# A change to a kernel

A Trainium2 kernel in raw Bass. Each change is traced through the code before it is run; then its result is given, and at the end why.

## The inputs

From the reference program:

~~~python
D_MODEL = 1024
BATCH = 1
SEQ = 1024
DEPTH = 1
DEC_BATCH = 1
DEC_SEQ = 64
PAST_LEN = 512
CHUNK = 64
D_MIX = D_MODEL
D_SSM = D_MIX // 2
D_CONV = D_MIX - D_SSM
SSM_GROUP = 16
N_SSM_GROUPS = D_SSM // SSM_GROUP
SSM_STATE = 64
CONV_WIDTH = 3
CONV_HEADS = 8
D_PROJ = D_SSM + 3 * D_CONV
N_EXPERTS = 64
TOP_K = 6
N_EXPERT_GROUPS = 8
TOPK_GROUPS = 4
D_EXPERT = 256
D_SHARED = D_EXPERT
ROUTED_SCALE = 2.5
MOE_BLOCK = 128
DEEPNORM_ALPHA = (2.0 * DEPTH) ** 0.25
DEEPNORM_BETA = (8.0 * DEPTH) ** -0.25
LN_EPS = 1e-5
RMS_EPS = 1e-6
kernel_name = 'hybrid_s5_shortconv_moe_stream'
~~~

The reference program's inputs, by name, type and shape:

~~~text
x_prompt: float32 [1, 1024, 1024]
x_sample: float32 [1, 64, 1024]
state_ssm_re: float32 [1, 1, 32, 64]
state_ssm_im: float32 [1, 1, 32, 64]
cache_conv: float32 [1, 1, 2, 512]
ln_in_g: float32 [1024]
ln_in_b: float32 [1024]
w_in: float32 [1, 1024, 2048]
lam_re: float32 [1, 32, 64]
lam_im: float32 [1, 32, 64]
log_dt: float32 [1, 32]
ssm_b_re: float32 [1, 32, 64, 16]
ssm_b_im: float32 [1, 32, 64, 16]
ssm_c_re: float32 [1, 32, 16, 64]
ssm_c_im: float32 [1, 32, 16, 64]
ssm_d: float32 [1, 512]
w_glu: float32 [1, 512, 512]
b_glu: float32 [1, 512]
conv_w: float32 [1, 3, 512]
beta_ssm: float32 [1, 512]
beta_conv: float32 [1, 512]
w_out: float32 [1, 1024, 1024]
ln1_g: float32 [1, 1024]
ln1_b: float32 [1, 1024]
w_router: float32 [1, 1024, 64]
router_bias: float32 [1, 64]
w_gate: float32 [1, 64, 1024, 256]
w_up: float32 [1, 64, 1024, 256]
w_down: float32 [1, 64, 256, 1024]
ws_gate: float32 [1, 1024, 256]
ws_up: float32 [1, 1024, 256]
ws_down: float32 [1, 256, 1024]
ln2_g: float32 [1, 1024]
ln2_b: float32 [1, 1024]
~~~

## The kernel

This version passes the check below. Parts that the changes do not touch are left out, as marked.

~~~python
from contextlib import ExitStack
import numpy as np
import concourse.bass as bass
from concourse import mybir
ALU = mybir.AluOpType
ACT = mybir.ActivationFunctionType
F32 = mybir.dt.float32
F32R = mybir.dt.float32r
I32 = mybir.dt.int32
BF16 = mybir.dt.bfloat16
P = 128
D = 1024
KD = D // P
# ... lines 14 to 19 left out
D_HALF = 512
KH = D_HALF // P
GROUPS = 32
GC = 16
STATE = 64
GT = P // GC
T = 8
NK = N_TOK // T
NKP = N_PROMPT // T
N_EXP = 64
N_EGRP = 8
TOP_GROUPS = 4
TOP_K = 6
D_EXP = 256
ROUTED_SCALE = 2.5
SLOT_SETS = N_TILES + 1
CW = 384
# ... lines 37 to 43 left out
ROUND = 12582912.0
# ... lines 45 to 50 left out
    def link(ins, sem=own):
        count[sem] = count.get(sem, 0) + 1
        ins.then_inc(sem, 1)
        eng.wait_ge(sem, count[sem])
    return link
def bc(ap, axis, n):
    shape = list(ap.shape)
    shape.insert(axis, n)
    return ap.unsqueeze(axis).to_broadcast(shape)
class Pools:
# ... lines 61 to 63 left out
    def sb(self, name, shape, dt=F32):
        return self.ctx.enter_context(self.nc.sbuf_tensor(f"{self.stage}_{name}", shape, dt))
    def ps(self, name, shape, dt=F32):
        return self.ctx.enter_context(self.nc.psum_tensor(f"{self.stage}_{name}", shape, dt))
    def sem(self, name):
        self.sems.append(self.nc.alloc_semaphore(f"{self.stage}_{name}"))
        return self.sems[-1]
# ... lines 71 to 74 left out
def trunk_stage(nc, io, keep, co):
    with ExitStack() as ctx:
# ... lines 77 to 99 left out
        s_const, s_pool = m.sem("const"), m.sem("pool")
# ... lines 101 to 110 left out
        def _(sp):
# ... lines 112 to 114 left out
            for k, (src, order) in enumerate((
                    (lr, (0, 1)), (li, (0, 1)), (h0, (0, 1)), (h0, (1, 0)))):
                slot = (0, 1, 3, 4)[k]
# ... lines 118 to 130 left out
        def _(act):
# ... lines 132 to 147 left out
            act.wait_ge(s_const, 1)
# ... lines 149 to 159 left out
            for i in range(N_TILES):
                act.wait_ge(s_stat, i + 1)
                act.activation(rs[:, i, 0:1], mv[:, i, 1:2], ACT.Sqrt, bias=eps[:, 0:1]).then_inc(s_std, 1)
# ... lines 163 to 170 left out
        def _(pool):
# ... lines 172 to 178 left out
            pool.memset(co.sign[0:64, :], 1.0).then_inc(s_const, 1)
            pool.wait_ge(s_const, 1)
# ... lines 181 to 186 left out
        def _(pe):
            pe.wait_ge(s_const, 1)
# ... lines 189 to 209 left out
        def _(v):
            link = chain(v, s_v)
            tt, ts, stt = v.tensor_tensor, v.tensor_scalar, v.scalar_tensor_tensor
# ... lines 213 to 221 left out
            v.sem_inc(s_rows, 1)
# ... lines 223 to 241 left out
            v.sem_inc(s_ang, 1)
# ... lines 243 to 274 left out
            v.wait_ge(s_const, 1)
# ... lines 276 to 338 left out
def mixing_stage(nc, io, keep, co):
    with ExitStack() as ctx:
        m = Pools(nc, ctx, "mix")
        RING = 3
# ... lines 343 to 370 left out
        sb = m.ps("ssm", [P, 4, 512])
        misc = m.ps("misc", [P, 512])
        s_w = [m.sem(f"w{i}") for i in range(RING)]
        s_small, s_const = m.sem("small"), m.sem("const")
# ... lines 375 to 379 left out
        s_tab, s_bu, s_app, s_hch, s_y, s_yev = (m.sem(n) for n in ("tab", "bu", "app", "hch", "y", "yev"))
# ... lines 381 to 460 left out
        def _(act):
            n = 0
            for kind, c in order:
                if kind in ("u", "v", "gb"):
                    for (lo, ln) in TOK_CHUNKS:
                        i = first[(kind, c)] + TOK_CHUNKS.index((lo, ln))
                        act.wait_ge(s_proj, i + 1)
                        src = proj[:, i % 3, 0:ln]
                        if kind == "u":
                            dst = gT[:, c, :].rearrange("p (s k) -> p k s", s=T)[:, lo // T:(lo + ln) // T, :]
                            src = src.rearrange("p (k s) -> p k s", s=T)
# ... lines 472 to 479 left out
                        act.activation(dst, src, ACT.Copy).then_inc(s_pact, 1)
                if kind == "T":
                    if c:
                        act.wait_ge(s_bu, 3 * c)
                    for h in range(2):
                        act.wait_ge(s_bpt, 2 * c + h + 1)
                        src = sb[:, h, :].rearrange("p (g q) -> p g q", g=4)
                        act.activation(bt[:, 4 * h:4 * h + 4, :], src, ACT.Copy).then_inc(s_bt, 1)
                        act.activation(btsw[:, 4 * h:4 * h + 4, 0:64], src[:, :, 64:128], ACT.Copy).then_inc(s_bt, 1)
                        act.activation(btsw[:, 4 * h:4 * h + 4, 64:128], src[:, :, 0:64], ACT.Copy).then_inc(s_bt, 1)
# ... lines 490 to 497 left out
        def _(pool):
# ... lines 499 to 537 left out
            pool.tensor_tensor(dd[:, :, :], dd[:, :, :], bc(keep.ident[0:GC, 0:GC], 1, GROUPS),
                               ALU.mult).then_inc(s_const, 1)
            pool.wait_ge(s_const, 1)
# ... lines 541 to 574 left out
        def _(pe):
            pn = 0
            for kind, c in order:
                if kind in column:
                    i = tiles.index((kind, c))
                    pe.wait_ge(s_w[i % RING], 16 * (i // RING + 1))
                    for lo, ln in TOK_CHUNKS:
                        if pn >= 3:
                            pe.wait_ge(*emptied[pn - 3])
                        for k in range(KD):
                            mm = pe.matmul(proj[:, pn % 3, 0:ln], win[:, i % RING, k, :], hT[:, k, lo:lo + ln],
                                           start=(k == 0), stop=(k == KD - 1))
                        mm.then_inc(s_proj, 1)
# ... lines 588 to 596 left out
                if kind == "S":
                    pe.wait_ge(s_c, c + 1)
                    for h in range(2):
                        for q in range(4):
                            gi = 4 * h + q
                            mm = pe.matmul(sb[0:GC, 2 + h, q * P:(q + 1) * P], co.bb[:, GT * c + gi, :],
                                           c1[:, gi, 0:T * GC], start=True, stop=True)
                    mm.then_inc(s_k, 1)
                    pe.wait_ge(s_bt, 6 * (c + 1))
                    pe.wait_ge(s_uin, 16 * T * (c + 1))
                    for j, (g0, gn) in enumerate(TRIPLES):
# ... lines 608 to 615 left out
                        for q in range(gn):
                            mm = pe.matmul(sb[:, b, q * NK:(q + 1) * NK], btsw[:, g0 + q, :], u[:, g0 + q, :],
                                           start=True, stop=True)
                        mm.then_inc(s_bu, 1)
                if kind == "Y":
                    pe.wait_ge(s_toep, 16 * T * (c + 1))
                    pe.wait_ge(s_rot, c + 1)
                    for j, (g0, gn) in enumerate(TRIPLES):
                        for q in range(gn):
# ... lines 625 to 627 left out
                            mm = pe.matmul(o, c2[:, gi, :], hs[:, gi, :], start=False, stop=True)
                        mm.then_inc(s_y, 1)
            pe.wait_ge(s_fin, KH)
            for k in range(2):
                pe.matmul(misc[0:GROUPS, k * P:(k + 1) * P], fin[:, k, 0, :], keep.ident[:, :], start=True, stop=False)
                mm = pe.matmul(misc[0:GROUPS, k * P:(k + 1) * P], fin[:, k, 1, :], swap[:, :], start=False, stop=True)
            mm.then_inc(s_finp, 1)
        @block.vector
        def _(v):
            link = chain(v, s_v)
            tt, ts, stt = v.tensor_tensor, v.tensor_scalar, v.scalar_tensor_tensor
# ... lines 639 to 661 left out
            def lags(c):
                gs = slice(GT * c, GT * (c + 1))
                v.wait_ge(s_k, c + 1)
                v.wait_ge(s_const, 1)
# ... lines 666 to 673 left out
            def scan(c):
# ... lines 675 to 691 left out
                if c == 0:
                    v.wait_ge(s_const, 1)
# ... lines 694 to 717 left out
            def conv(c):
                v.wait_ge(s_const, 1)
# ... lines 720 to 752 left out
def gate_stage(nc, io, keep, w):
    with ExitStack() as ctx:
# ... lines 755 to 768 left out
        s_wg, s_small = m.sem("wg"), m.sem("small")
        s_raw = [m.sem(f"raw{k}") for k in range(3)]
        s_const, s_g, s_v = m.sem("const"), m.sem("gch"), m.sem("vch")
        s_gelu, s_glu, s_sig, s_mix, s_sq, s_added = (m.sem(n) for n in ("gelu", "glu", "sig", "mix", "sq", "added"))
        s_ysq, s_ss, s_rt, s_high = (m.sem(n) for n in ("ysq", "ss", "rt", "high"))
# ... lines 774 to 795 left out
        def _(sp):
            sp.dma_start(w_glu[:, :, :], io.w_glu[0].rearrange("(k p) n -> p k n", p=P)).then_inc(s_wg, 16)
            with nc.allow_non_contiguous_dma(reason="per-channel rows"):
                sp.dma_start(bglu[:, :], io.b_glu[0].rearrange("(c p) -> p c", p=P)).then_inc(s_small, 16)
                sp.dma_start(beta[:, 0:KH], io.beta_ssm[0].rearrange("(c p) -> p c", p=P)).then_inc(s_small, 16)
                sp.dma_start(beta[:, KH:KD], io.beta_conv[0].rearrange("(c p) -> p c", p=P)).then_inc(s_small, 16)
            sources = {"out": io.w_out, "dn": io.ws_down}
            for j, (kind, k) in enumerate(PIECES):
                if j >= 3:
                    if PIECES[j - 3][0] == "out":
                        sp.wait_ge(s_low_dve, j - 2)
                    else:
                        sp.wait_ge(s_low_pool, j - 2 - KD)
                at = place(j)[0]
                if kind == "in":
                    for half, src in enumerate((io.ws_gate, io.ws_up)):
                        src = src[0].rearrange("(k p) n -> p k n", p=P)[:, 2 * k:2 * k + 2, :]
                        sp.dma_start(at[:, :, D_EXP * half:D_EXP * (half + 1)], src).then_inc(s_raw[j % 3], 16)
# ... lines 814 to 818 left out
        def _(act):
            act.wait_ge(s_const, 1)
# ... lines 821 to 838 left out
            for n, (ch, mo) in enumerate(glu):
# ... lines 840 to 843 left out
                act.activation(sig[:, n % 2, 0:ln], pl[:, n % 4, 0:ln], ACT.Sigmoid,
                               bias=bglu[:, mo:mo + 1]).then_inc(s_sig, 1)
# ... lines 846 to 851 left out
            act.activation(w.rr[:, :, :].rearrange("p a b -> p (a b)"), pm[:, 0:2 * N_TILES], ACT.Sqrt,
                           bias=w.eps[:, 0:1], scale=1.0 / D_HALF).then_inc(s_rt, 1)
        @block.gpsimd
        def _(pool):
# ... lines 856 to 861 left out
            pool.memset(w.eps[:, 1:2], LN_EPS).then_inc(s_const, 1)
# ... lines 863 to 869 left out
            pool.sem_inc(s_ysq, 1)
            for j in range(KD, len(PIECES)):
                at, hi, lo = place(j)
                pool.wait_ge(s_high, j + 1)
                pool.tensor_tensor(lo, at, hi.bitcast(F32), ALU.subtract).then_inc(s_low_pool, 1)
        @block.tensor
        def _(pe):
            def squares(part, tiles):
                for i in tiles:
                    mm = pe.matmul(pm[:, 2 * i + part:2 * i + part + 1], ssq[:, part, i * P:(i + 1) * P], ones[:, :],
# ... lines 880 to 883 left out
            per = CW // P
            for n, (ch, mo) in enumerate(glu):
# ... lines 886 to 888 left out
                for k in range(KH):
                    mm = pe.matmul(pl[:, n % 4, 0:ln], w_glu[:, k, mo * P:(mo + 1) * P],
                                   gn[:, k, lo:lo + ln], start=(k == 0), stop=(k == KH - 1))
                mm.then_inc(s_glu, 1)
# ... lines 893 to 899 left out
            squares(0, range(per * 2, N_TILES)).then_inc(s_ss, 1)
        @block.vector
        def _(v):
            link = chain(v, s_v)
            tt, stt = v.tensor_tensor, v.scalar_tensor_tensor
            v.wait_ge(s_const, 1)
# ... lines 906 to 914 left out
            def low(j):
                at, hi, lo = place(j)
                v.wait_ge(s_high, j + 1)
                stt(out=lo, in0=at, scalar=beta[:, j:j + 1], in1=hi.bitcast(F32), op0=ALU.mult,
                    op1=ALU.subtract).then_inc(s_low_dve, 1)
# ... lines 920 to 931 left out
def project_stage(nc, io, keep, w):
    with ExitStack() as ctx:
# ... lines 934 to 947 left out
        pt = m.ps("pt", [P, 2, 512])
# ... lines 949 to 968 left out
        def _(act):
# ... lines 970 to 988 left out
            def normalise(i):
                act.wait_ge(s_zd, i + 1)
                act.activation(rs[:, 0:1], mv[:, 1:2], ACT.Sqrt, bias=w.eps[:, 1:2]).then_inc(s_std, 1)
# ... lines 992 to 994 left out
            def silu(i):
# ... lines 996 to 1000 left out
                act.activation(sg[:, :], pg[:, 0:D_EXP], ACT.Silu).then_inc(s_silu, 1)
# ... lines 1002 to 1030 left out
        def _(pe):
            def split_product(out, a, b, free):
# ... lines 1033 to 1035 left out
                for i, (s, t) in enumerate(terms):
                    mm = pe.matmul(out, s, t, start=(i == 0), stop=(i == len(terms) - 1))
                return mm
            def project(i, h):
# ... lines 1040 to 1043 left out
                for part in range(2):
                    ks = slice(KH * part, KH * (part + 1))
                    mm = split_product(po[:, n % 2, part, :], (in_h[:, i % 2, ks, :], in_l[:, i % 2, ks, :]),
                                       (w.out_h[:, ks, :], w.out_l[:, ks, :]), slice(512 * h, 512 * (h + 1)))
                mm.then_inc(s_po, 1)
# ... lines 1049 to 1064 left out
            def down(i):
                pe.wait_ge(s_hl, i + 1)
                if i + 1 < N_TILES:
                    pe.wait_ge(s_xl, i + 2)
                else:
                    pe.wait_ge(s_ao, 2 * i)
                for h in range(2):
                    split_product(pt[:, h, :], (hid_h, hid_l), (w.dn_h, w.dn_l),
                                  slice(512 * h, 512 * (h + 1))).then_inc(s_pd, 1)
            def enter(i):
# ... lines 1075 to 1079 left out
                split_product(pg[:, :], (x_h, x_l), (w.in_h, w.in_l), slice(0, 2 * D_EXP)).then_inc(s_pg, 1)
            for i in steps:
# ... lines 1082 to 1089 left out
                if i >= 2:
                    down(i - 2)
# ... lines 1092 to 1094 left out
        def _(v):
            link = chain(v, s_v)
            tt, stt = v.tensor_tensor, v.scalar_tensor_tensor
            def in_low(i):
                for part, src in enumerate((gT, ycT)):
                    ks = slice(KH * part, KH * (part + 1))
                    v.wait_ge(s_inh, 2 * i + part + 1)
                    low = tt(in_l[:, i % 2, ks, :], src[:, :, i * P:(i + 1) * P], in_h[:, i % 2, ks, :].bitcast(F32),
                             ALU.subtract)
                low.then_inc(s_inl, 1)
            def total(i, h):
# ... lines 1106 to 1113 left out
                link(stt(out=z, in0=po[:, n % 2, 0, :], scalar=w.rr[:, i, 0:1], in1=res[:, cols],
                         op0=ALU.mult, op1=ALU.add))
                link(stt(out=z, in0=po[:, n % 2, 1, :], scalar=w.rr[:, i, 1:2], in1=z, op0=ALU.mult, op1=ALU.add), s_z)
                link(v.bn_stats(stats[:, h, :], z))
            def norm(i):
                link(v.bn_aggr(mv[:, :], stats[:, :, :]), s_zd)
                v.wait_ge(s_std, i + 1)
                link(v.reciprocal(rs[:, 0:1], rs[:, 0:1]))
                link(stt(out=rs[:, 1:2], in0=mv[:, 0:1], scalar=-1.0, in1=rs[:, 0:1], op0=ALU.mult, op1=ALU.mult),
# ... lines 1123 to 1127 left out
            def hid_low(i):
                v.wait_ge(s_hh, i + 1)
                tt(hid_l[:, :, :], pm[:, 128:384].rearrange("p (k t) -> p k t", k=2), hid_h[:, :, :].bitcast(F32),
                   ALU.subtract).then_inc(s_hl, 1)
            def x_low(i):
                for h in range(2):
                    v.wait_ge(s_xh, 2 * i + h + 1)
                    low = tt(x_l[:, 4 * h:4 * h + 4, :], pt[:, h, :].rearrange("p (k t) -> p k t", k=4),
                             x_h[:, 4 * h:4 * h + 4, :].bitcast(F32), ALU.subtract)
                low.then_inc(s_xl, 1)
            def hidden(i):
# ... lines 1139 to 1141 left out
                tt(hid[:, :], sg[:, :], pg[:, D_EXP:], ALU.mult).then_inc(s_hid, 1)
            def add_shared(i):
                v.wait_ge(s_tok[i % 3], 16 * (i // 3 + 1))
                for h in range(2):
                    cols = slice(512 * h, 512 * (h + 1))
                    v.wait_ge(s_pd, 2 * i + h + 1)
                    stt(out=x[:, i % 3, cols], in0=x[:, i % 3, cols], scalar=ALPHA, in1=pt[:, h, :], op0=ALU.mult,
# ... lines 1149 to 1159 left out
                if i < N_TILES:
                    total(i, 1)
                    norm(i)
                if i >= 2:
                    add_shared(i - 2)
                if 1 <= i <= N_TILES:
                    hidden(i - 1)
def routing_stage(nc, io, keep, rt):
    with ExitStack() as ctx:
        m = Pools(nc, ctx, "route")
# ... lines 1170 to 1176 stand in the diff
        lower = m.sb("lower", [P, NG, NG])
# ... lines 1178 to 1187 stand in the diff
        wt = m.sb("wt", [P, NT, NE])
# ... lines 1189 to 1214 stand in the diff
        @block.gpsimd
        def _(pool):
            link = chain(pool, s_g)
# ... lines 1218 to 1226 stand in the diff
            link(pool.memset(one_e[:, :], 1.0))
            link(pool.tensor_scalar(evens[:, :], rt.slot[0:1, 0:64], 2.0, 1.5, ALU.mult, ALU.add))
            for tile in range(NT):
                link(pool.memset(rt.vals[:, 0, tile, 1:2], float(tile)))
            link(pool.tensor_copy(rt.vals[:, 0, :, 0:1], row[:, 0:1].unsqueeze(1).to_broadcast([P, NT, 1])))
            link(pool.memset(rt.vals[:, 0, :, 2:3], 1.0))
            link(pool.tensor_copy(rt.vals[:, 1, :, 0:3], rt.vals[:, 0, :, 0:3]))
            link(pool.memset(ones_b[:, :], 1.0))
# ... lines 1235 to 1260 stand in the diff
                    mx = v.max(g8[:, i, g, :], sel[:, i, per * g:per * (g + 1)])
            link(mx)
            link(tt(gs[:, :, :], g8[:, :, :, 0], g8[:, :, :, 1], ALU.add))
# ... lines 1264 to 1269 stand in the diff
            link(tt(gt[:, :, :, :], gt[:, :, :, :], ge[:, :, :, :], ALU.add))
# ... lines 1271 to 1322 stand in the diff
            link(tt(cmp[:, :], cmp[:, :], nblk[:, :], ALU.mult))
            link(v.reduce_sum(tmp1[:, :], cmp[:, :], axis=mybir.AxisListType.X))
# ... lines 1325 to 1343 stand in the diff
            link(ts(tmp1[0:1, :], tmp1[0:1, :], 2.0, None, ALU.mult))
            link(v.tensor_copy(rt.tab[0:1, 4, 0:1], tmp1[0:1, :]))
# ... lines 1346 to 1353 stand in the diff
        info = m.sb("info", [P, 8])
        tmp = m.sb("tmp", [P, 2])
        idx_g, idx_s = m.sb("idx_g", [P, 2], I32), m.sb("idx_s", [P, 2], I32)
        new, cur = m.sb("new", [P, 2, 2]), m.sb("cur", [P, 2, 2])
        xg = m.sb("xg", [P, 2, D])
        x_h, x_l = m.sb("x_h", [P, 2, KD, P], F32R), m.sb("x_l", [P, 2, KD, P], F32R)
        sg = m.sb("sg", [P, 2, D_EXP])
        hid = m.sb("hid", [P, 2, D_EXP])
        hid_h, hid_l = m.sb("hid_h", [P, 2, 2, P], F32R), m.sb("hid_l", [P, 2, 2, P], F32R)
        y = m.sb("y", [P, 2, D])
        p_gu = m.ps("p_gu", [P, 2, 512])
        p_dn = m.ps("p_dn", [P, 2, 512])
        p_tr = m.ps("p_tr", [P, 2, 512])
        p_ht = m.ps("p_ht", [P, 512])
        p_im = m.ps("p_im", [P, 512])
        up_done, down_done, x_turned, info_done, hid_turned = (m.sem(n) for n in ("gu", "dn", "tr", "im", "ht"))
        silu_done, xh_done, y_act, up_h_done, dn_h_done, hidh_done = (
            m.sem(n) for n in ("silu", "xh", "ya", "uph", "dnh", "hh"))
        pick_done, hid_done, xl_done, hidl_done, idx_done, y_dve, up_l_dve, dn_l_dve, s_v, s_cur = (
            m.sem(n) for n in ("pick", "hid", "xl", "hl", "ix", "yd", "upl", "dnl", "vch", "cur_s"))
# ... lines 1374 to 1380 stand in the diff
        w_u = io.w_up[0].rearrange("e (k p) n -> e p k n", p=P)
        w_d = io.w_down[0].rearrange("e (k p) n -> e p k n", p=P)
        HEAD = 3
        DVE_K = 5
        def wait(eng, sem, value):
            if not isinstance(value, int) or value > 0:
                eng.wait_ge(sem, value)
        def dma_count(n, par):
            return n * 8 + (16 - 8 * par)
        def over_blocks(eng, body):
            last = eng.value_load(rt.tab[0:1, 4, 0:1], min_val=N_EXP, max_val=P - 8)
# ... lines 1392 to 1397 left out
        def entry(eng, k, n, top):
            ap = rt.tab[0:1, k, n:n + 1] if isinstance(n, int) else rt.tab[0:1, k, bass.ds(n, 1)]
            return eng.value_load(ap, min_val=0, max_val=top)
        @block.sync
        def _(sp):
            def gate_up(e, par, until):
                wait(sp, up_l_dve, until)
                wait(sp, up_l_pool, until)
                sp.sem_inc(sp_go, 1)
                for half, src, sem in ((0, w_g, gate_in), (1, w_u, up_in)):
                    wait(sp, sem, e * 16)
                    sp.sem_inc(sp_go, 1)
                    src = src[e:e + 1] if isinstance(e, int) else src[bass.ds(e, 1)]
                    sp.dma_start(raw_up[:, par, :, D_EXP * half:D_EXP * (half + 1)],
                                 src.rearrange("a p k n -> (a p) k n")).then_inc(sem, 16)
            def down(e, par, until):
                wait(sp, dn_l_dve, until)
                wait(sp, dn_l_pool, until)
                sp.sem_inc(sp_go, 1)
                wait(sp, down_in, e * 16)
# ... lines 1418 to 1426 stand in the diff
                    gate_up(b + u, u, until)
                    down(b + u, u, until)
        @block.scalar
        def _(act):
            def up_high(n, par):
                e, slot = entry(act, 0, n, N_EXP - 1), entry(act, 2, n, 1)
                wait(act, up_done, n - 1)
                wait(act, gate_in, e * 16 + 16)
                wait(act, up_in, e * 16 + 16)
                act.sem_inc(act_go, 1)
                for lo, hi in ((0, DVE_K), (DVE_K, KD)):
                    act.activation(up_h[:, par, lo:hi, :],
                                   raw_up[:, bass.ds(slot, 1), lo:hi, :].rearrange("p a k n -> p (a k) n"),
                                   ACT.Copy).then_inc(up_h_done, 1)
            def down_high(n, par):
                e, slot = entry(act, 0, n, N_EXP - 1), entry(act, 2, n, 1)
                wait(act, down_done, n - 1)
                wait(act, down_in, e * 16 + 16)
                act.sem_inc(act_go, 1)
                for k in range(2):
                    act.activation(dn_h[:, par, k, :],
                                   raw_dn[:, bass.ds(slot, 1), k, :].rearrange("p a n -> p (a n)"),
                                   ACT.Copy).then_inc(dn_h_done, 1)
            def silu(n, par):
                wait(act, up_done, n + 1)
                wait(act, hid_done, n - 1)
                act.activation(sg[:, par, :], p_gu[:, par, 0:D_EXP], ACT.Silu).then_inc(silu_done, 1)
# ... lines 1454 to 1483 left out
        def _(pool):
            bound = pool.to_reg(N_TOK - 1)
            def gather(n, par):
                wait(pool, idx_done, n + 1)
                wait(pool, x_turned, n - 1)
                pool.sem_inc(go, 1)
                pool.indirect_dma_start(out=xg[:, par, :], out_offset=None, in_=io.tok,
                                        in_offset=bass.IndirectOffsetOnAxis(ap=idx_g[:, par:par + 1], axis=0),
                                        bounds_check=bound, oob_is_err=False).then_inc(gathered[par], 16)
            def scatter(n, par):
# ... lines 1494 to 1496 left out
                pool.sem_inc(go, 1)
                pool.indirect_dma_start(out=io.acc, in_=y[:, par, :], in_offset=None,
                                        out_offset=bass.IndirectOffsetOnAxis(ap=idx_s[:, par:par + 1], axis=0),
                                        bounds_check=bound, oob_is_err=False,
                                        compute_op=ALU.add).then_inc(added[par], 16)
            def up_low(n, par):
                slot = entry(pool, 2, n, 1)
                wait(pool, up_h_done, n * 2 + 2)
                pool.sem_inc(go, 1)
                pool.tensor_tensor(up_l[:, par, DVE_K:, :],
                                   raw_up[:, bass.ds(slot, 1), DVE_K:, :].rearrange("p a k n -> p (a k) n"),
                                   up_h[:, par, DVE_K:, :].bitcast(F32), ALU.subtract).then_inc(up_l_pool, 1)
            def down_low(n, par):
                slot = entry(pool, 2, n, 1)
                wait(pool, dn_h_done, n * 2 + 2)
                pool.sem_inc(go, 1)
                pool.tensor_tensor(dn_l[:, par, 1, :],
                                   raw_dn[:, bass.ds(slot, 1), 1, :].rearrange("p a n -> p (a n)"),
                                   dn_h[:, par, 1, :].bitcast(F32), ALU.subtract).then_inc(dn_l_pool, 1)
# ... lines 1516 to 1535 left out
        def _(pe):
            def split_product(out, a, b, free):
# ... lines 1538 to 1540 left out
                for i, (x, w) in enumerate(terms):
                    mm = pe.matmul(out, x, w, start=(i == 0), stop=(i == len(terms) - 1))
                return mm
            def up(n, par):
# ... lines 1545 to 1548 left out
                split_product(p_gu[:, par, :], (x_h[:, par], x_l[:, par]), (up_h[:, par], up_l[:, par]),
                              slice(0, 2 * D_EXP)).then_inc(up_done, 1)
            def down(n, par):
                wait(pe, dn_l_dve, n + 1)
                wait(pe, dn_l_pool, n + 1)
                wait(pe, hidl_done, n + 1)
                wait(pe, y_act, n)
                wait(pe, y_dve, n)
                for h in range(2):
                    mm = split_product(p_dn[:, h, :], (hid_h[:, par], hid_l[:, par]), (dn_h[:, par], dn_l[:, par]),
                                       slice(512 * h, 512 * (h + 1)))
                mm.then_inc(down_done, 1)
# ... lines 1561 to 1567 left out
            def look_up(n, par):
                wait(pe, pick_done, n + 1)
                wait(pe, idx_done, n)
                for k in range(N_TILES):
                    mm = pe.matmul(p_im[:, 0:6], pick[:, par, k, :], rt.vals[:, par, k, :], start=(k == 0),
                                   stop=(k == N_TILES - 1))
                mm.then_inc(info_done, 1)
# ... lines 1575 to 1595 left out
        def _(v):
            tt, ts, stt = v.tensor_tensor, v.tensor_scalar, v.scalar_tensor_tensor
            def choose(n, par):
# ... lines 1599 to 1603 left out
                v.tensor_copy(rt.vals[:, par, :, 3:6].unsqueeze(2), rt.parts[:, :, bass.ds(e, 1), :]).then_inc(pick_done, 1)
            def index(n, par):
                count = [0]
                def link(ins):
                    count[0] += 1
                    ins.then_inc(s_v, 1)
                    v.wait_ge(s_v, n * LINKS + count[0])
# ... lines 1611 to 1631 left out
            def up_low(n, par):
                slot = entry(v, 2, n, 1)
                wait(v, up_h_done, n * 2 + 1)
                tt(up_l[:, par, 0:DVE_K, :], raw_up[:, bass.ds(slot, 1), 0:DVE_K, :].rearrange("p a k n -> p (a k) n"),
                   up_h[:, par, 0:DVE_K, :].bitcast(F32), ALU.subtract).then_inc(up_l_dve, 1)
            def down_low(n, par):
                slot = entry(v, 2, n, 1)
                wait(v, dn_h_done, n * 2 + 1)
                tt(dn_l[:, par, 0, :], raw_dn[:, bass.ds(slot, 1), 0, :].rearrange("p a n -> p (a n)"),
                   dn_h[:, par, 0, :].bitcast(F32), ALU.subtract).then_inc(dn_l_dve, 1)
# ... lines 1642 to 1652 left out
            def hid_low(n, par):
                wait(v, hidh_done, n + 1)
                tt(hid_l[:, par, :, :], p_ht[:, 0:2 * P].rearrange("p (k t) -> p k t", k=2),
                   hid_h[:, par, :, :].bitcast(F32), ALU.subtract).then_inc(hidl_done, 1)
# ... lines 1657 to 1678 left out
def final_stage(nc, io, keep):
    with ExitStack() as ctx:
# ... lines 1681 to 1710 left out
        def _(act):
# ... lines 1712 to 1714 left out
            for i in range(N_TILES):
                act.wait_ge(s_stat, i + 1)
                act.activation(rs[:, i, 0:1], mv[:, i, 1:2], ACT.Sqrt, bias=eps[:, 0:1]).then_inc(s_std, 1)
                act.wait_ge(s_rs, i + 1)
                act.activation(x[:, i, :], x[:, i, :], ACT.Identity, bias=rs[:, i, 1:2],
                               scale=rs[:, i, 0:1]).then_inc(s_nm, 1)
        @block.vector
        def _(v):
            link = chain(v, s_v)
            def scale(i):
                v.wait_ge(s_std, i + 1)
                link(v.reciprocal(rs[:, i, 0:1], rs[:, i, 0:1]))
# ... lines 1727 to 1742 left out
def build(nc, args):
    io = Names()
    io.x_prompt, io.x_sample, io.state_ssm_re = args["x_prompt"], args["x_sample"], args["state_ssm_re"]
    io.state_ssm_im, io.cache_conv, io.ln_in_g = args["state_ssm_im"], args["cache_conv"], args["ln_in_g"]
    io.ln_in_b, io.w_in, io.lam_re = args["ln_in_b"], args["w_in"], args["lam_re"]
    io.lam_im, io.log_dt, io.ssm_b_re = args["lam_im"], args["log_dt"], args["ssm_b_re"]
    io.ssm_b_im, io.ssm_c_re, io.ssm_c_im = args["ssm_b_im"], args["ssm_c_re"], args["ssm_c_im"]
    io.ssm_d, io.w_glu, io.b_glu = args["ssm_d"], args["w_glu"], args["b_glu"]
    io.conv_w, io.beta_ssm, io.beta_conv = args["conv_w"], args["beta_ssm"], args["beta_conv"]
    io.w_out, io.ln1_g, io.ln1_b = args["w_out"], args["ln1_g"], args["ln1_b"]
    io.w_router, io.router_bias, io.w_gate = args["w_router"], args["router_bias"], args["w_gate"]
    io.w_up, io.w_down, io.ws_gate = args["w_up"], args["w_down"], args["ws_gate"]
    io.ws_up, io.ws_down, io.ln2_g = args["ws_up"], args["ws_down"], args["ln2_g"]
    io.ln2_b, io.out_y_p, io.out_y_s = args["ln2_b"], args["out_y_p"], args["out_y_s"]
    io.out_ssm_re_p, io.out_ssm_im_p, io.out_conv_p = args["out_ssm_re_p"], args["out_ssm_im_p"], args["out_conv_p"]
    io.out_ssm_re_s, io.out_ssm_im_s, io.out_conv_s = args["out_ssm_re_s"], args["out_ssm_im_s"], args["out_conv_s"]
    def dram(name, shape):
        return nc.dram_tensor(name, shape, F32, kind="Internal").ap()
    io.resid = dram("resid", (ROWS, D))
    io.ud = dram("ud", (D_HALF, N_TOK))
    io.yd = dram("yd", (D_HALF, N_TOK))
    io.tok = dram("tok", (ROWS, D))
    io.acc = dram("acc", (ROWS, D))
    with ExitStack() as ctx:
        m = Pools(nc, ctx, "keep")
        keep = Names()
        keep.ident = m.sb("ident", [P, P])
        keep.scores = m.sb("scores", [P, N_TILES, N_EXP])
        with ExitStack() as half:
            h = Pools(nc, half, "keep")
            keep.gT = h.sb("gT", [P, KH, ROWS])
            keep.ycT = h.sb("ycT", [P, KH, ROWS])
            with ExitStack() as first:
                f = Pools(nc, first, "co")
                keep.hT = f.sb("hT", [P, KD, N_TOK])
# ... lines 1778 to 1794 left out
                trunk_stage(nc, io, keep, co)
                mixing_stage(nc, io, keep, co)
            output_stage(nc, io, keep)
        with ExitStack() as moe:
            r = Pools(nc, moe, "rt")
            rt = Names()
            rt.slot = r.sb("slot", [P, P * SLOT_SETS])
            rt.dummy = r.sb("dummy", [P, 1])
            rt.vals = r.sb("vals", [P, 2, N_TILES, 6], BF16)
# ... lines 1804 to 1809 stand in the diff
    return
_INS = ['x_prompt', 'x_sample', 'state_ssm_re', 'state_ssm_im', 'cache_conv', 'ln_in_g', 'ln_in_b', 'w_in', 'lam_re',
        'lam_im', 'log_dt', 'ssm_b_re', 'ssm_b_im', 'ssm_c_re', 'ssm_c_im', 'ssm_d', 'w_glu', 'b_glu', 'conv_w',
        'beta_ssm', 'beta_conv', 'w_out', 'ln1_g', 'ln1_b', 'w_router', 'router_bias', 'w_gate', 'w_up', 'w_down',
        'ws_gate', 'ws_up', 'ws_down', 'ln2_g', 'ln2_b']
_OUTS = [("out_y_p", (1, 1024, 1024)), ("out_y_s", (1, 64, 1024)),
         ("out_ssm_re_p", (1, 1, 32, 64)), ("out_ssm_im_p", (1, 1, 32, 64)), ("out_conv_p", (1, 1, 2, 512)),
         ("out_ssm_re_s", (1, 1, 32, 64)), ("out_ssm_im_s", (1, 1, 32, 64)), ("out_conv_s", (1, 1, 2, 512))]
def kernel(**inputs):
# ... lines 1819 to 1829 left out
        args[name] = nc.dram_tensor(f"{name}_dram", shape, _mybir.dt.from_np(_np.dtype("float32")),
                                    kind="ExternalOutput").ap()
# ... lines 1832 to 1834 left out
~~~

## The check

Each version is built for the chip and then run in the instruction-level simulator with its race detector on. The run must end, and the outputs must be finite and agree with the reference within bounds. A version can fail by a data race, a semaphore race, a deadlock, NaN or inf, wrong values, a read of memory that it has not written, or a refusal by the build. The simulator fills memory that was never written with NaN and refuses most reads of bytes that still belong to an earlier tile.

## Change 1, to the kernel above

~~~diff
--- before.py
+++ after.py
@@ -1170,7 +1170,9 @@
         NT, NE, NG = N_TILES, N_EXP, N_EGRP
         bias = m.sb("bias", [P, NE])
         sc = m.sb("sc", [P, NT, NE])
-        sel = m.sb("sel", [P, NT, NE])
+        BIG, TAKEN = 3e38, -2e38
+        sel = m.sb("sel", [P, NT, NE + 2])
+        left = m.sb("left", [P, NT, NE + 2])
         g8 = m.sb("g8", [P, NT, NG, 8])
         gs = m.sb("gs", [P, NT, NG])
         gt, ge = m.sb("gt", [P, NT, NG, NG]), m.sb("ge", [P, NT, NG, NG])
@@ -1178,10 +1180,6 @@
         gm = m.sb("gm", [P, NT, NG])
         pen = m.sb("pen", [P, NT, NG])
         t8 = m.sb("t8", [P, NT, 8])
-        i8 = m.sb("i8", [P, NT, 8], mybir.dt.uint32)
-        f8 = m.sb("f8", [P, NT, 8])
-        iota_e = m.sb("iota_e", [P, NE])
-        hot = m.sb("hot", [P, NT, NE, TOP_K])
         mask = m.sb("mask", [P, NT, NE])
         mask_b = m.sb("mask_b", [P, NT, NE], BF16)
         wsum = m.sb("wsum", [P, NT])
@@ -1189,26 +1187,37 @@
         rest = m.sb("rest", [P, NT, NE])
         upper = m.sb("upper", [P, P], BF16)
         ones_b = m.sb("ones_b", [P, P], BF16)
-        carry = m.sb("carry", [P, NT + 1, NE])
         pos = m.sb("pos", [P, NT, NE])
+        limits = m.sb("limits", [P, NT - 1])
+        above = m.sb("above", [P, NE, NT - 1])
         nblk, ends, cmp = m.sb("nblk", [P, NE]), m.sb("ends", [P, NE]), m.sb("cmp", [P, NE])
         one_e = m.sb("one_e", [P, NE])
         row = m.sb("row", [P, 1])
         eo, jo, over, tmp1 = (m.sb(n, [P, 1]) for n in ("eo", "jo", "over", "tmp1"))
         evens = m.sb("evens", [1, 64])
         tabf = m.sb("tabf", [1, 4, P])
-        odds = m.sb("odds", [1, NE // 2])
-        isodd = m.sb("isodd", [1, P, NE // 2])
+        half, odd = m.sb("half", [P, 1]), m.sb("odd", [P, 1])
         slot_i = m.sb("slot_i", [P, P * SLOT_SETS], I32)
-        ps = m.ps("ps", [P, 4, 512])
+        ps = m.ps("ps", [P, 3, 512])
         pt = m.ps("pt", [P, 512])
         s_bias, s_const, s_g, s_v = m.sem("bias"), m.sem("const"), m.sem("gch"), m.sem("vch")
         s_sig, s_mask, s_pos, s_eo, s_t, s_split, s_lg = (m.sem(n) for n in ("sig", "mask", "pos", "eo", "t", "split", "lg"))
+        s_lower, s_sum = m.sem("lower"), m.sem("sum")
         block = ctx.enter_context(nc.Block())
         HALVES = [(0, 5), (5, 4)]
         @block.sync
         def _(sp):
             sp.dma_start(bias[:, :], io.router_bias[0].partition_broadcast(P)).then_inc(s_bias, 16)
+            for e in range(2):
+                for side, src, sem in ((0, io.w_gate, rt.gate_in), (1, io.w_up, rt.up_in)):
+                    if e:
+                        sp.wait_ge(sem, 16 * e)
+                    sp.dma_start(rt.raw_up[:, e, :, D_EXP * side:D_EXP * (side + 1)],
+                                 src[0, e].rearrange("(k p) n -> p k n", p=P)).then_inc(sem, 16)
+                if e:
+                    sp.wait_ge(rt.down_in, 16 * e)
+                sp.dma_start(rt.raw_dn[:, e, :, :], io.w_down[0, e].rearrange("(k p) n -> p k n", p=P)).then_inc(
+                    rt.down_in, 16)
         @block.scalar
         def _(act):
             act.activation(sc[:, :, :], keep.scores[:, :, :], ACT.Sigmoid).then_inc(s_sig, 1)
@@ -1218,9 +1227,10 @@
             link(pool.memset(lower[:, :, :], 1.0))
             link(pool.affine_select(out=lower[:, :, :], in_=lower[:, :, :], compare_op=ALU.is_gt, fill=0.0, base=0,
                                     pattern=[[1, NG], [-1, NG]], channel_multiplier=0))
+            pool.sem_inc(s_lower, 1)
             link(pool.iota(slot_i[:, :], pattern=[[1, P * SLOT_SETS]], base=0, channel_multiplier=0))
             link(pool.tensor_copy(rt.slot[:, :], slot_i[:, :]))
-            link(pool.tensor_copy(iota_e[:, :], rt.slot[:, 0:NE]))
+            link(pool.tensor_scalar(limits[:, :], rt.slot[:, 0:NT - 1], float(P), float(P) + 0.5, ALU.mult, ALU.add))
             link(pool.iota(slot_i[:, 0:1], pattern=[[1, 1]], base=0, channel_multiplier=1))
             link(pool.tensor_copy(row[:, :], slot_i[:, 0:1]))
             link(pool.tensor_scalar(rt.dummy[:, :], row[:, :], float(ROWS), None, ALU.add))
@@ -1235,26 +1245,42 @@
             link(pool.affine_select(out=upper[:, :], in_=ones_b[:, :], compare_op=ALU.is_gt, fill=0.0, base=0,
                                     pattern=[[1, P]], channel_multiplier=-1))
             pool.memset(rt.tab[:, :, :], 0).then_inc(s_const, 1)
+            pool.wait_ge(s_sum, 1)
+            link(pool.tensor_tensor(wt[:, :, :], wt[:, :, :], bc(wsum[:, :], 2, NE), ALU.mult))
+            link(pool.tensor_scalar(wt[:, :, :], wt[:, :, :], ROUTED_SCALE, None, ALU.mult))
+            src = wt
+            for k in range(3):
+                link(pool.tensor_copy(rt.parts[:, :, :, k], src[:, :, :]))
+                if k < 2:
+                    link(pool.tensor_tensor(rest[:, :, :], src[:, :, :], rt.parts[:, :, :, k], ALU.subtract))
+                    src = rest
         @block.tensor
         def _(pe):
+            pe.wait_ge(s_const, 1)
             pe.wait_ge(s_mask, 1)
             for k, (lo, n) in enumerate(HALVES):
                 pe.matmul(ps[:, k, 0:n * NE], upper[:, :], mask_b[:, lo:lo + n, :].rearrange("p a b -> p (a b)"),
-                          start=True, stop=True)
-                mm = pe.matmul(ps[:, 2 + k, 0:n * NE], ones_b[:, :],
-                               mask_b[:, lo:lo + n, :].rearrange("p a b -> p (a b)"), start=True, stop=True)
+                          start=True, stop=False)
+                for j in range(lo + n - 1):
+                    a = max(j + 1, lo)
+                    for i in range(a, lo + n):
+                        pe.matmul(ps[:, k, (i - lo) * NE:(i - lo + 1) * NE], ones_b[:, :], mask_b[:, j, :],
+                                  start=False, stop=(j == lo + n - 2))
+            for j in range(NT):
+                mm = pe.matmul(ps[:, 2, 0:NE], ones_b[:, :], mask_b[:, j, :], start=(j == 0), stop=(j == NT - 1))
             mm.then_inc(s_pos, 1)
             pe.wait_ge(s_eo, 1)
             pe.transpose(pt[0:1, 0:P], eo[:, 0:1], keep.ident[:, :])
-            pe.transpose(pt[0:1, P:2 * P], jo[:, 0:1], keep.ident[:, :]).then_inc(s_t, 1)
+            pe.transpose(pt[0:1, P:2 * P], jo[:, 0:1], keep.ident[:, :])
+            pe.transpose(pt[0:1, 2 * P:3 * P], odd[:, 0:1], keep.ident[:, :]).then_inc(s_t, 1)
         @block.vector
         def _(v):
             link = chain(v, s_v)
             tt, ts, stt = v.tensor_tensor, v.tensor_scalar, v.scalar_tensor_tensor
             v.wait_ge(s_bias, 16)
             v.wait_ge(s_sig, 1)
-            v.wait_ge(s_const, 1)
-            link(tt(sel[:, :, :], sc[:, :, :], bc(bias[:, :], 1, NT), ALU.add))
+            link(v.memset(sel[:, :, NE:], BIG))
+            link(tt(sel[:, :, 0:NE], sc[:, :, :], bc(bias[:, :], 1, NT), ALU.add))
             per = NE // NG
             for i in range(NT):
                 for g in range(NG):
@@ -1264,6 +1290,7 @@
             other, own = bc(gs[:, :, :], 2, NG), bc(gs[:, :, :], 3, NG)
             tt(gt[:, :, :, :], other, own, ALU.is_gt)
             link(tt(ge[:, :, :, :], other, own, ALU.is_equal))
+            v.wait_ge(s_lower, 1)
             for i in range(NT):
                 lo = tt(ge[:, i, :, :], ge[:, i, :, :], lower[:, :, :], ALU.mult)
             link(lo)
@@ -1271,52 +1298,28 @@
             link(v.reduce_sum(gm[:, :, :], gt[:, :, :, :], axis=mybir.AxisListType.X))
             link(ts(gm[:, :, :], gm[:, :, :], TOP_GROUPS - 0.5, None, ALU.is_lt))
             link(ts(pen[:, :, :], gm[:, :, :], 1e30, -1e30, ALU.mult, ALU.add))
-            sel4 = sel[:, :, :].rearrange("p t (g e) -> p (t g) e", g=NG)
-            gmf, penf = (bc(a[:, :, :].rearrange("p t g -> p (t g)"), 2, per) for a in (gm, pen))
-            link(tt(sel4, sel4, gmf, ALU.mult))
-            link(tt(sel4, sel4, penf, ALU.add))
+            sel4 = sel[:, :, 0:NE].rearrange("p t (g e) -> p t g e", g=NG)
+            link(tt(sel4, sel4, bc(gm[:, :, :], 3, per), ALU.mult))
+            link(tt(sel4, sel4, bc(pen[:, :, :], 3, per), ALU.add))
             for i in range(NT):
-                mx = v.max(t8[:, i, :], sel[:, i, :])
+                mx = v.max(t8[:, i, :], sel[:, i, 0:NE])
             link(mx)
+            link(v.memset(t8[:, :, TOP_K:], BIG))
             for i in range(NT):
-                mx = v.max_index(i8[:, i, :], t8[:, i, :], sel[:, i, :])
-            link(mx)
-            link(v.tensor_copy(f8[:, :, :], i8[:, :, :]))
-            for i in range(NT):
-                eq = tt(hot[:, i, :, :], bc(f8[:, i, 0:TOP_K], 1, NE), bc(iota_e[:, :], 2, TOP_K), ALU.is_equal)
-            link(eq)
-            link(v.reduce_sum(mask[:, :, :], hot[:, :, :, :], axis=mybir.AxisListType.X))
+                mr = v.match_replace(left[:, i, :], t8[:, i, :], sel[:, i, :], TAKEN)
+            link(mr)
+            link(ts(mask[:, :, :], left[:, :, 0:NE], TAKEN / 2, None, ALU.is_lt))
             link(v.memset(mask[LAST_ROWS:P, NT - 1, :], 0.0))
             link(v.tensor_copy(mask_b[:, :, :], mask[:, :, :]), s_mask)
             link(tt(wt[:, :, :], sc[:, :, :], mask[:, :, :], ALU.mult))
             link(v.reduce_sum(wsum[:, :], wt[:, :, :], axis=mybir.AxisListType.X))
             link(ts(wsum[:, :], wsum[:, :], 1e-30, None, ALU.max))
-            link(v.reciprocal(wsum[:, :], wsum[:, :]))
-            link(tt(wt[:, :, :], wt[:, :, :], bc(wsum[:, :], 2, NE), ALU.mult))
-            link(ts(wt[:, :, :], wt[:, :, :], ROUTED_SCALE, None, ALU.mult))
-            src = wt
-            for k in range(3):
-                link(v.tensor_copy(rt.parts[:, :, :, k], src[:, :, :]))
-                if k < 2:
-                    link(tt(rest[:, :, :], src[:, :, :], rt.parts[:, :, :, k], ALU.subtract))
-                    src = rest
+            link(v.reciprocal(wsum[:, :], wsum[:, :]), s_sum)
             v.wait_ge(s_pos, 1)
-            link(v.memset(carry[:, 0, :], 0.0))
-            for i in range(NT):
-                k, o = (0, i) if i < 5 else (1, i - 5)
-                link(tt(carry[:, i + 1, :], carry[:, i, :], ps[:, 2 + k, o * NE:(o + 1) * NE], ALU.add))
-            for k, (lo, n) in enumerate(HALVES):
-                p = tt(pos[:, lo:lo + n, :], ps[:, k, 0:n * NE].rearrange("p (a b) -> p a b", a=n),
-                       carry[:, lo:lo + n, :], ALU.add)
-            link(p)
-            link(ts(pos[:, :, :], pos[:, :, :], 1.0, None, ALU.add))
-            link(tt(pos[:, :, :], pos[:, :, :], mask[:, :, :], ALU.mult))
-            link(ts(rt.posm[:, :, :], pos[:, :, :], -1.0, None, ALU.add))
-            cnt = carry[:, NT, :]
-            link(v.memset(nblk[:, :], 1.0))
-            for j in range(1, NT):
-                link(ts(cmp[:, :], cnt, float(P * j) + 0.5, None, ALU.is_gt))
-                link(tt(nblk[:, :], nblk[:, :], cmp[:, :], ALU.add))
+            v.wait_ge(s_const, 1)
+            link(tt(above[:, :, :], bc(ps[:, 2, 0:NE], 2, NT - 1), bc(limits[:, :], 1, NE), ALU.is_gt))
+            link(v.reduce_sum(nblk[:, :], above[:, :, :], axis=mybir.AxisListType.X))
+            link(ts(nblk[:, :], nblk[:, :], 1.0, None, ALU.add))
             link(v.tensor_tensor_scan(ends[:, :], one_e[:, :], nblk[:, :], 0.0, ALU.mult, ALU.add))
             link(ts(cmp[:, :], ends[:, :], row[:, 0:1], None, ALU.is_le))
             link(v.reduce_sum(eo[:, :], cmp[:, :], axis=mybir.AxisListType.X))
@@ -1325,19 +1328,22 @@
             link(tt(jo[:, :], row[:, :], tmp1[:, :], ALU.subtract))
             link(tt(over[:, :], row[:, :], ends[:, NE - 1:NE], ALU.is_ge))
             link(ts(eo[:, :], eo[:, :], float(NE - 1), None, ALU.min))
+            link(ts(half[:, :], eo[:, :], 0.5, -0.25, ALU.mult, ALU.add))
+            link(ts(half[:, :], half[:, :], ROUND, None, ALU.add))
+            link(ts(half[:, :], half[:, :], ROUND, None, ALU.subtract))
+            link(stt(out=odd[:, :], in0=half[:, :], scalar=-2.0, in1=eo[:, :], op0=ALU.mult, op1=ALU.add))
             link(ts(over[:, :], over[:, :], 1000.0, None, ALU.mult))
             link(tt(jo[:, :], jo[:, :], over[:, :], ALU.add))
             link(ts(jo[:, :], jo[:, :], float(SLOT_SETS - 1), None, ALU.min))
             link(ts(jo[:, :], jo[:, :], float(P), None, ALU.mult), s_eo)
+            for k, (lo, n) in enumerate(HALVES):
+                p = ts(pos[:, lo:lo + n, :], ps[:, k, 0:n * NE].rearrange("p (a b) -> p a b", a=n), 1.0, None, ALU.add)
+            link(p)
+            link(tt(pos[:, :, :], pos[:, :, :], mask[:, :, :], ALU.mult))
+            link(ts(rt.posm[:, :, :], pos[:, :, :], -1.0, None, ALU.add))
             v.wait_ge(s_t, 1)
-            for k in range(2):
-                link(v.tensor_copy(tabf[0:1, k, 0:P], pt[0:1, k * P:(k + 1) * P]))
-            odd = rt.slot[0:1, 0:NE // 2]
-            link(ts(odds[:, :], odd, 2.0, 1.0, ALU.mult, ALU.add))
-            link(tt(isodd[:, :, :], bc(tabf[0:1, 0, 0:P], 2, NE // 2), bc(odds[:, :], 1, P), ALU.is_equal))
-            link(v.reduce_sum(tabf[0:1, 2, 0:P], isodd[:, :, :], axis=mybir.AxisListType.X))
+            link(v.tensor_copy(rt.tab[0:1, 0:3, 0:P], pt[0:1, 0:3 * P].rearrange("p (k n) -> p k n", k=3)))
             link(v.tensor_copy(tabf[0:1, 3, 0:NE], ends[0:1, :]))
-            link(v.tensor_copy(rt.tab[0:1, 0:3, 0:P], tabf[:, 0:3, 0:P]))
             link(v.tensor_copy(rt.tab[0:1, 3, 0:NE], tabf[:, 3, 0:NE]))
             link(tt(evens[:, :], evens[:, :], ends[0:1, NE - 1:NE].to_broadcast([1, 64]), ALU.is_lt))
             link(v.reduce_sum(tmp1[0:1, :], evens[:, :], axis=mybir.AxisListType.X))
@@ -1346,8 +1352,7 @@
 def expert_stage(nc, io, keep, rt):
     with ExitStack() as ctx:
         m = Pools(nc, ctx, "moe")
-        raw_up = m.sb("raw_up", [P, 2, KD, 2 * D_EXP])
-        raw_dn = m.sb("raw_dn", [P, 2, 2, D])
+        raw_up, raw_dn = rt.raw_up, rt.raw_dn
         up_h, up_l = m.sb("up_h", [P, 2, KD, 2 * D_EXP], F32R), m.sb("up_l", [P, 2, KD, 2 * D_EXP], F32R)
         dn_h, dn_l = m.sb("dn_h", [P, 2, 2, D], F32R), m.sb("dn_l", [P, 2, 2, D], F32R)
         pick = m.sb("pick", [P, 2, N_TILES, P], BF16)
@@ -1374,7 +1379,7 @@
         up_l_pool, dn_l_pool = m.sem("uplp"), m.sem("dnlp")
         gathered = [m.sem("ga0"), m.sem("ga1")]
         added = [m.sem("sc0"), m.sem("sc1")]
-        gate_in, up_in, down_in = m.sem("wg"), m.sem("wu"), m.sem("wd")
+        gate_in, up_in, down_in = rt.gate_in, rt.up_in, rt.down_in
         go, act_go, sp_go, zeroed = m.sem("go"), m.sem("act_go"), m.sem("sp_go"), m.sem("zeroed")
         block = ctx.enter_context(nc.Block())
         w_g = io.w_gate[0].rearrange("e (k p) n -> e p k n", p=P)
@@ -1418,9 +1423,6 @@
                 sp.sem_inc(sp_go, 1)
                 src = w_d[e:e + 1] if isinstance(e, int) else w_d[bass.ds(e, 1)]
                 sp.dma_start(raw_dn[:, par, :, :], src.rearrange("a p k n -> (a p) k n")).then_inc(down_in, 16)
-            for e in range(2):
-                gate_up(e, e, 0)
-                down(e, e, 0)
             with sp.Fori(2, N_EXP - 1, 2) as b:
                 for u in range(2):
                     until = entry(sp, 3, b + (u - 2), P)
@@ -1804,6 +1806,9 @@
             rt.parts = r.sb("parts", [P, N_TILES, N_EXP, 3], BF16)
             rt.posm = r.sb("posm", [P, N_TILES, N_EXP])
             rt.tab = r.sb("tab", [1, 5, P + 8], I32)
+            rt.raw_up = r.sb("raw_up", [P, 2, KD, 2 * D_EXP])
+            rt.raw_dn = r.sb("raw_dn", [P, 2, 2, D])
+            rt.gate_in, rt.up_in, rt.down_in = r.sem("gate_in"), r.sem("up_in"), r.sem("down_in")
             routing_stage(nc, io, keep, rt)
             expert_stage(nc, io, keep, rt)
         final_stage(nc, io, keep)
~~~

### Trace

1. Hunks in order.
- `sel` grows to [P, NT, 66] and `left` is new. `i8`, `f8`, `iota_e`, `hot`, `carry`, `odds`, `isodd` go. `limits`, `above`, `half`, `odd`, `s_lower`, `s_sum` come, and `ps` shrinks to three banks.
- Sync in routing loads experts 0 and 1 into `rt.raw_up`, `rt.raw_dn`.
- Pool signals `s_lower`, builds `limits`, and after `s_const` does the weight split behind `s_sum`.
- Tensor accumulates prefixes in banks 0 and 1, totals in bank 2, and transposes `odd`.
- Vector uses `match_replace`, a broadcast block count, parity by rounding, and one copy from `pt` to `rt.tab`.
- The expert stage takes buffers and semaphores from `rt` and drops its two first loads. `build` allocates them.

2. Does Vector read `lower` too early, its `s_const` wait being moved? Pool runs `link(pool.affine_select(...lower...))`, and `link` makes Pool wait for completion before `pool.sem_inc(s_lower, 1)`. Vector has `v.wait_ge(s_lower, 1)` before the `lower` loop. `limits`, `row`, `one_e` and `rt.tab` are first touched by Vector after `v.wait_ge(s_const, 1)`, which follows every linked Pool write issued before `s_const` is raised. Closed. `upper` and `ones_b` are covered by Tensor's own `pe.wait_ge(s_const, 1)`.

3. Selection. Columns 64 and 65 of `sel` hold 3e38, finite in fp32. The 4-D view and both broadcasts are [P,9,8,8]. Kept groups get `pen` = 0 and others become -1e30. `v.max` reads 0:64, so padding stays out. `t8` entries 6 and 7 then become 3e38 after `link(mx)`. `match_replace` over 66 columns meets six expert values and two paddings. Could the repeated 3e38 take an expert? There are exactly two padded matches, so none is taken. `left` < -1e38 holds only for replaced values; -1e30 is larger. With 32 candidates in the kept groups, six are always real. Exact ties consume separate occurrences, provided each list entry takes one occurrence, as `max_index` with repeats had also to give. The Trainium skill does not state the argument order; the line has the form of the removed `max_index(i8, t8, sel)`. The memset and max writes to `t8` are both linked.

4. Prefix sums. k=0, lo=0, n=5: the first matmul writes columns 0:320 of bank 0 with start=True, setting the written bits there. j=0 adds mask tile 0 to i=1..4; j=1 to 2..4; j=3 to i=4, columns 256:320. k=1, lo=5, n=4: j=0..4 add to i=5..8 at columns 0:256 of bank 1; j=5 to 6..8; j=7 to i=8. Each tile i receives all j<i exactly once. Only the last slice carries stop=True; does an unstopped slice lose anything? The Trainium skill's PSUM page states that `last_mm` has no observable effect. Start=True clears only its own bank, so banks 0, 1 and 2 do not disturb each other. Bank 2 sums j=0..8, starting at j=0.

5. Vector reads these banks after `s_pos`, carried by the last total matmul. Matmuls complete in program order, by the Trainium skill's tensor page. Afterwards Tensor waits for `s_eo` and writes only `pt`, while Vector reads `ps` banks 0 and 1 for `pos`. Are those in one bank? `ps` has [3, 512] fp32, three whole banks, and `pt` is a fourth. No collision.

6. Block count: `limits[j]` = 128·j + 128.5 for j=0..7, giving 128.5 up to 1024.5. The removed loop used P·j + 0.5 for j=1..8, the same thresholds. `above` is [P,64,8] from [P,64,8] operands, one of them from PSUM, which Vector may take. Adding 1 gives the old `nblk`. `pos` is prefix + 1, masked, minus 1, the old formula.

7. Parity. For `eo`=0: -0.25 rounds to 0, odd 0. For 7: 3.25 rounds to 3, odd 1. For 63: 31.25 to 31, odd 1. The ROUND add and subtract are separate linked operations, so fp32 rounding takes effect. `odd` is linked before the link that raises `s_eo`. The three transposes fill `pt[0:1, 0:384]`, 1536 bytes within a bank. Rows come out as eo, jo, odd, matching `tab` rows 0, 1, 2; Vector casts exact integers into `rt.tab`, cleared by Pool before `s_const`.

8. Weight split on Pool. `wt` is written and waited for by Vector; the reciprocal then raises `s_sum`. Pool waits on it, then each operation is linked, which meets the GpSimd page's warning about consecutive Pool instructions. No operand is PSUM. Does Vector touch `wt`, `rest` or `rt.parts` afterwards? None of its later lines do. Order of waits: Pool raises `s_const` before waiting for `s_sum`; Vector reaches `s_sum` needing only `s_lower`; Tensor needs `s_const` and `s_mask`. No cycle. Pool's tail precedes the block's end, before the expert stage reads `rt.parts`.

9. Weight loads. For e=0 each semaphore goes 0 to 16; e=1 first waits for 16, then goes to 32. So a wait for 16 cannot be met by two mixed transfers. The destination [P,8,256] and [P,2,1024] match the sources with the same `(k p) n` layout. In the expert stage the loop begins at b=2 with `wait(sp, sem, e * 16)` = 32, and Scalar waits e·16+16 = 16 for expert 0 and 32 for expert 1. Counts agree. `sp_go` loses its increments from the removed calls; no printed line waits on it.

10. Lifetime. `rt` buffers and semaphores belong to the `moe` stack and span both stages, so loads in flight at the routing block's end keep their bytes. Routing's own cleanup covers the semaphores of its `m`. The lines of `Pools` that clear or release (61 to 63, 71 to 74) are left out. Space: 32768 + 16384 bytes join routing, whose own tensors total some 35 KiB; the expert stage's sum is unchanged.

11. Weighing. No step found a fault. The riskiest new access is the load across stages into `rt.raw_up`, closed by `wait(act, gate_in, e * 16 + 16)` and `wait(act, up_in, e * 16 + 16)` on semaphores of the same `rt` pool. What remains is the hidden `Pools` cleanup and the builder's handling of `match_replace`. The forecast is a pass.

Verdict before the run: it passes the check (chance of passing: 84 in 100).

### Result

The version passed the check.

## Why change 1 passed

A near version failed with a data race:

~~~text
RaceCondition: Single-core race (core 0)
READ(route_upper) without proper synchronization with prior op WRITE(route_upper) which is Pool instruction #452, but this READ is only synchronized with Pool instructions through #430.
Prior Instruction I-5063 :  PL TensorScalarAffineSelect wait:S[route_gch]>=23 out=[dt.bfloat16@route_upper_set:[[128, 128], [1, 128]]] in=[R[Pool_zero], dt.bfloat16@route_ones_b_set:[[128, 128], [1, 128]]] base=0 pattern=[[1, 128]] channel_multiplier=-1 compare_op=AluOpType.is_gt fill_value=nan  update:S[route_gch]++1
[cut]
~~~

From that version to this one:

~~~diff
--- before.py
+++ after.py
@@ -1257,4 +1257,5 @@
         @block.tensor
         def _(pe):
+            pe.wait_ge(s_const, 1)
             pe.wait_ge(s_mask, 1)
             for k, (lo, n) in enumerate(HALVES):
~~~

The easiest place to break is the start of Tensor's block. Removing Vector's early `v.wait_ge(s_const, 1)` takes away an order that Tensor inherited. Before the change, Vector passed that wait before it produced `mask_b`, so `pe.wait_ge(s_mask, 1)` implied that Pool had finished `upper` and `ones_b`. Now the only signal from Pool that the mask chain waits for is `s_lower`, which Pool raises long before those tables exist. Vector's moved `v.wait_ge(s_const, 1)` comes after the mask and cannot help Tensor.

The added `pe.wait_ge(s_const, 1)` closes this. Pool raises `s_const` on the memset of `rt.tab`, after linked waits on the writes of `ones_b` and `upper`.

The near version lacks just that line. Its message names the read of `route_upper` against Pool instruction #452, the `affine_select` that writes it, with Tensor synchronized only through #430. That bound likely comes from `s_lower` by way of `s_mask`; the message does not name the path. The rule is that a wait covers a producer only if the signal follows the producer's completion. The code shows which signals do, and the message confirms the missing one. What the near version does on a chip was not run.

The trace in hindsight. The forecast was right. Step 2 decided it: it found that `upper` and `ones_b` are "covered by Tensor's own `pe.wait_ge(s_const, 1)`", though it did not say what protection the moved Vector wait had given. Step 8 is false in "Vector reaches `s_sum` needing only `s_lower`": Vector also waits for `s_bias` at 16 and `s_sig` at 1. Neither depends on Pool, so its finding of no cycle stands. Step 3 rested partly on a guess about `match_replace` and its repeated list entries. Step 10 left the cleanup lines of `Pools` open. The pass settles both doubts for this check. The prefix ranges, thresholds 128.5 to 1024.5, parity cases and weight semaphore values recount correctly.

To carry over. When a change moves a wait later on one engine, list the other engines that got their order through signals sent after the old wait, and check for every table they read that they still wait for a signal that follows its producer's completion, directly or through another engine.
